# A change to a kernel

A Trainium2 kernel in Tile. Each change is traced through the code before it is run; then its result is given, and at the end why.

## The inputs

From the reference program:

~~~python
D_MODEL = 1024
BATCH = 1
SEQ = 1024
DEPTH = 1
N_HEADS = 16
HEAD_DIM = D_MODEL // N_HEADS
D_ATTN = N_HEADS * HEAD_DIM
BLOCK_Q = 128
SB_SCALE = HEAD_DIM ** -0.5
POOL_WINDOWS = (2, 4, 8, 16)
N_POOL_GROUPS = len(POOL_WINDOWS)
D_POOL = D_MODEL
POOL_GROUP_DIM = D_POOL // N_POOL_GROUPS
SPLITS = (D_ATTN, D_ATTN, D_ATTN, D_ATTN, D_POOL, D_POOL, D_MODEL, D_MODEL)
IN_COLS = sum(SPLITS)
EPS = 1e-6
kernel_name = "hybrid_stickbreak_pool_block"
_drawn_inputs = setup_inputs
def setup_inputs(seed: int = 0) -> dict:
    key = jax.random.key(seed)
    ks = jax.random.split(key, 13)
    f32 = jnp.float32
    nrm = lambda k, shape, s: jax.random.normal(k, shape, f32) * s
    return {
        "x": nrm(ks[0], (BATCH, SEQ, D_MODEL), 1.0),
        "c": nrm(ks[1], (BATCH, D_MODEL), 1.0),
        "norm_gain": 1.0 + nrm(ks[2], (DEPTH, D_MODEL), 0.05),
        "w_ada": nrm(ks[3], (DEPTH, D_MODEL, 3 * D_MODEL), 0.5 * D_MODEL ** -0.5),
        "b_ada": nrm(ks[4], (DEPTH, 3 * D_MODEL), 0.01),
        "w_in": nrm(ks[5], (DEPTH, D_MODEL, IN_COLS), D_MODEL ** -0.5),
        "pool_w": nrm(ks[6], (DEPTH, N_POOL_GROUPS, POOL_GROUP_DIM, POOL_GROUP_DIM), POOL_GROUP_DIM ** -0.5),
        "pool_scale": 1.0 + nrm(ks[7], (DEPTH, D_POOL), 0.1),
        "w_branch_a": nrm(ks[8], (DEPTH, D_ATTN, D_MODEL), D_ATTN ** -0.5),
        "w_branch_b": nrm(ks[9], (DEPTH, D_POOL, D_MODEL), D_POOL ** -0.5),
        "w_out": nrm(ks[10], (DEPTH, D_MODEL, D_MODEL), D_MODEL ** -0.5),
        "final_gain": 1.0 + nrm(ks[11], (D_MODEL,), 0.05),
    }
def setup_inputs(seed=0):
    import zlib
    import numpy as np
    out = dict(_drawn_inputs(seed))
    spreads = {}
    factors = {'norm_gain': 5.294, 'b_ada': 8.0, 'pool_scale': 5.329}
    for name, (base, spread) in spreads.items():
        noise = np.random.default_rng([zlib.crc32(name.encode()), seed]).standard_normal(out[name].shape)
        drawn = base * np.exp(spread * noise) if base else spread * noise
        out[name] = __import__('jax').numpy.asarray(drawn.astype(out[name].dtype))
    for name, factor in factors.items():
        out[name] = (out[name] * factor).astype(out[name].dtype)
    return out
~~~

## The kernel

This version passes the check below.

~~~python
from contextlib import ExitStack
import concourse.bass as bass
import concourse.tile as tile
from concourse import mybir
from concourse._compat import with_exitstack
from concourse.masks import make_identity
F32 = mybir.dt.float32
F32R = mybir.dt.float32r
AF = mybir.ActivationFunctionType
ALU = mybir.AluOpType
PSUM = bass.MemoryType.PSUM
P = 128
D = 1024
S = 1024
KB = D // P
NP = 8
QUANTA = (56, 56, 56, 56, 56, 56, 56, 52)
MA_AT = (6, 12, 18, 24, 24, 24, 24, 24)
HD = 64
EPS = 1e-6
WINDOWS = (2, 4, 8, 16)
CQ, CK, CV, CZA, CU, CZB, CMA, CMB = (8 * i for i in range(8))
@with_exitstack
def block_kernel(ctx, tc, a, out):
    nc = tc.nc
    v, act, gp = nc.vector, nc.scalar, nc.gpsimd
    def pool(name, **kw):
        return tc.tile_pool(name=name, bufs=1, reuse_waits="tile", **kw)
    const = ctx.enter_context(pool("const"))
    big = ctx.enter_context(pool("big"))
    wts = ctx.enter_context(pool("wts"))
    dram = ctx.enter_context(tc.tile_pool(name="dram", bufs=1, space=bass.MemoryType.DRAM))
    psp = ctx.enter_context(tc.tile_pool(name="psp", bufs=2, space=PSUM))
    def bank(tag, name):
        return psp.tile([P, 512], F32, tag=tag, name=name)
    ga_d = dram.tile([NP, P, 2, S], F32, name="ga_d")
    sa_d = dram.tile([KB, P, S], F32, name="sa_d")
    g_d = dram.tile([1, D], F32, name="g_d")
    v_d = dram.tile([8, P, D], F32, name="v_d")
    sb_d = dram.tile([KB, P, S], F32, name="sb_d")
    mb_d = dram.tile([KB, P, S], F32, name="mb_d")
    ident = const.tile([P, P], F32, name="ident")
    make_identity(nc, ident)
    ones = const.tile([P, P], F32, name="ones")
    gp.memset(ones, 1.0)
    mhalf = const.tile([P, 8], F32, name="mhalf")
    gp.memset(mhalf, -0.5)
    vecs = const.tile([P, 40], F32, name="vecs")
    nc.sync.dma_start(vecs, a["vecs"])
    c_v, gain_v, psc_v = vecs[:, 0:8], vecs[:, 8:16], vecs[:, 16:24]
    bada_v = vecs[:, 24:40]
    pinned = [False]
    def order(op):
        def issue(*args, **kw):
            ins = op(*args, **kw)
            if pinned[0]:
                tc.keep_in_program_order(ins)
        return issue
    mm = order(nc.tensor.matmul)
    def transpose(dst, src):
        order(nc.tensor.transpose)(dst, src, ident)
    def split(src, shape, pl, tag, bufs, hi_eng, lo_eng, name):
        hl = pl.tile([shape[0], 2] + list(shape[1:]), F32R, tag=tag, bufs=bufs, name=name)
        hi, lo = hl[:, 0], hl[:, 1]
        copy_to(hi_eng, hi, src)
        lo_eng.tensor_tensor(lo, src, hi.bitcast(F32), op=ALU.subtract)
        return hi, lo
    def copy_to(eng, dst, src):
        if eng is act:
            act.copy(dst, src)
        elif eng is gp:
            gp.tensor_scalar(dst, src, 1.0, 0.0, op0=ALU.mult, op1=ALU.add)
        else:
            v.tensor_copy(dst, src)
    def load_w(src, name, hi_eng, lo_eng):
        raw = wts.tile([P, KB, P], F32, tag="raw", bufs=2, name=name + "_raw")
        nc.sync.dma_start(raw.rearrange("p k c -> p (k c)"), src)
        return split(raw, [P, KB, P], wts, "whl", 2, hi_eng, lo_eng, name)
    def mm3(ps, whl, mhl, kbs, mov, first=True, last=True):
        (wh, wl), (mh, ml) = whl, mhl
        n = len(kbs)
        for i, kb in enumerate(kbs):
            for j, (w, m) in enumerate(((wh, mh), (wh, ml), (wl, mh))):
                mm(
                    ps, w[:, kb], mov(m, kb),
                    start=first and i == 0 and j == 0, stop=last and i == n - 1 and j == 2,
                )
    hT = big.tile([P, 2, KB, S], F32R, tag="hm", bufs=1, name="hT")
    h_hi, h_lo = hT[:, 0], hT[:, 1]
    def hmov(sh):
        return lambda m, kb: m[:, kb, sh * 512:sh * 512 + 512]
    def project(ct, name, use, he, le):
        whl = load_w(a["w_in"][ct], name, he, le)
        for sh in range(2):
            ps = bank("pj", f"{name}_{sh}")
            mm3(ps, whl, (h_hi, h_lo), range(KB), hmov(sh))
            use(sh, ps)
    def sigmoid_out(pl, bufs, dst, name):
        def use(sh, ps):
            sg = pl.tile([P, 512], F32, tag="sg", bufs=bufs, name=f"{name}_sg{sh}")
            act.activation(sg, ps, AF.Sigmoid)
            act.dma_start(dst[:, sh * 512:sh * 512 + 512], sg)
        return use
    early = ExitStack()
    first = early.enter_context(pool("first"))
    with pool("init") as init:
        sig = const.tile([P, 8], F32, name="csig")
        act.activation(sig, c_v, AF.Sigmoid)
        sc = const.tile([P, 8], F32, name="csilu")
        v.tensor_mul(sc, c_v, sig)
        affb = const.tile([P, 8], F32, name="affb")
        v.scalar_tensor_tensor(affb, bada_v[:, 8:16], 1.0, gain_v, ALU.add, ALU.mult)
        mod = [init.tile([P, 2], F32, name=f"mod{kb}") for kb in range(KB)]
        xs = [init.tile([P, D], F32, name=f"x{sb}") for sb in range(4)]
        def load(dst, src):
            tc.keep_in_program_order(nc.sync.dma_start(dst, src))
        def load_x(sb):
            if sb in (4, 6):
                pr = init.tile([P, 2, D], F32, tag="wa", bufs=3, name=f"x{sb}")
                xs.extend([pr[:, 0], pr[:, 1]])
            load(xs[sb], a["x"][sb * P:(sb + 1) * P, :])
        def norm_x(sb):
            st = init.tile([P, 4], F32, tag="st", bufs=4, name=f"st{sb}")
            junk = init.tile([P, D], F32, tag="junk", bufs=1, name=f"junk{sb}")
            act.activation(junk, xs[sb], AF.Square, accum_out=st[:, 0:1])
            gp.tensor_scalar(st[:, 1:2], st[:, 0:1], 1.0 / D, EPS, op0=ALU.mult, op1=ALU.add)
            gp.tensor_tensor(st[:, 2:3], st[:, 1:2], mhalf[:, 0:1], op=ALU.pow)
            v.tensor_scalar_mul(xs[sb], xs[sb], st[:, 2:3])
        was = {}
        def load_mod(kb, parts=1):
            was[kb] = init.tile([P, KB, 2 * P], F32, tag="wa", bufs=3, name=f"wa{kb}")
            n = KB // parts
            for i in range(parts):
                load(was[kb][:, i * n:i * n + n].rearrange("p k c -> p (k c)"), a["w_mod"][kb][:, i * n * 2 * P:(i + 1) * n * 2 * P])
        def modulation(kb):
            if kb == KB:
                return
            wa = was.pop(kb)
            nv = KB if kb < NA else 6
            acc = init.tile([P, 2 * P], F32, tag="acc", bufs=2, name=f"acc{kb}")
            v.tensor_scalar_mul(acc, wa[:, 0], sc[:, 0:1])
            for k in range(1, nv):
                v.scalar_tensor_tensor(acc, wa[:, k], sc[:, k:k + 1], acc, ALU.mult, ALU.add)
            parts = [acc]
            for k in range(nv, KB):
                acg = init.tile([P, 2 * P], F32, tag="acg", bufs=2, name=f"acg{kb}_{k}")
                gp.tensor_scalar_mul(acg, wa[:, k], sc[:, k:k + 1])
                parts.insert(0, acg)
            mps = bank("av", f"mps{kb}")
            for i in range(2):
                for k, part in enumerate(parts):
                    mm(mps[:, i:i + 1], part[:, i * P:(i + 1) * P], ones[:, 0:1], start=k == 0, stop=k == len(parts) - 1)
            order(act.activation)(mod[kb][:, 0:1], mps[:, 0:1], AF.Identity, bias=bada_v[:, kb:kb + 1])
            order(act.activation)(mod[kb][:, 1:2], mps[:, 1:2], AF.Identity, bias=affb[:, kb:kb + 1], scale=gain_v[:, kb:kb + 1])
        xts = {}
        def turn_x(sh, kb):
            pt = xts[sh, kb] = bank("tr", f"xt{sh}_{kb}")
            for i in range(4):
                transpose(pt[:, i * P:(i + 1) * P], xs[4 * sh + i][:, kb * P:(kb + 1) * P])
        def make_h(sh, kb, lo_eng):
            hf = init.tile([P, 512], F32, tag="hf", bufs=3, name=f"hf{sh}_{kb}")
            order(act.activation)(hf, xts.pop((sh, kb)), AF.Identity, bias=mod[kb][:, 0:1], scale=mod[kb][:, 1:2])
            sl = slice(sh * 512, sh * 512 + 512)
            order(act.copy)(h_hi[:, kb, sl], hf)
            lo_eng.tensor_sub(h_lo[:, kb, sl], hf, h_hi[:, kb, sl].bitcast(F32))
        NA = 6
        tags = ("pj", "pj", "z", "z", "av", "tr")
        def first_w(i):
            raw = wts.tile([P, KB, P], F32, tag="raw", bufs=2, name=f"wmb{i}_raw")
            load(raw.rearrange("p k c -> p (k c)"), a["w_in"][CMB + i])
            pl, tag, n = (first, "whl0", NA) if i < NA else (wts, "whl", 2)
            hl = pl.tile([P, 2, KB, P], F32R, tag=tag, bufs=n, name=f"wmb{i}")
            order(act.copy)(hl[:, 0], raw)
            gp.tensor_sub(hl[:, 1], raw, hl[:, 0].bitcast(F32))
            return hl[:, 0], hl[:, 1]
        use = [sigmoid_out(first, 3, sb_d[i], f"mb{i}") for i in range(KB)]
        load_mod(0, 2)
        for sb in range(4):
            load_x(sb)
            norm_x(sb)
        whl, accs = [], [bank(t, f"mba{i}") for i, t in enumerate(tags)]
        h = (h_hi, h_lo)
        pinned[0] = True
        for kb in range(KB + 1):
            kp, sl = kb - 1, slice(0, 512)
            for kind in ("wm" if kb == 0 else "mw"):
                if kind == "m" and kb + 1 < KB:
                    load_mod(kb + 1)
                if kind == "w" and kb < NA:
                    whl.append(first_w(kb))
            todo = [(i, k) for i in range(min(kb, NA)) for k in range(0 if i == kp else kp, kb)]
            for n, (i, k) in enumerate(todo):
                if n == 1:
                    modulation(kb)
                mm(accs[i], whl[i][0][:, k], h_hi[:, k, sl], start=k == 0, stop=False)
                mm(accs[i], whl[i][1][:, k], h_hi[:, k, sl], start=False, stop=False)
            if len(todo) < 2:
                modulation(kb)
            for i, k in todo:
                mm(accs[i], whl[i][0][:, k], h_lo[:, k, sl], start=False, stop=k == KB - 1)
            if kb < KB:
                if kb == 0:
                    turn_x(0, 0)
                make_h(0, kb, gp)
                if kb + 1 < KB:
                    turn_x(0, kb + 1)
        pinned[0] = False
        for i in range(NA, KB):
            whl.append(first_w(i))
        for sb in range(4, 8):
            load_x(sb)
        for i in range(NA):
            use[i](0, accs[i])
        for sb in range(4, 8):
            norm_x(sb)
        for i in range(NA, KB):
            ps = bank("pj", f"mb{i}_0")
            mm3(ps, whl[i], h, range(KB), hmov(0))
            use[i](0, ps)
        for kb in range(KB):
            turn_x(1, kb)
            make_h(1, kb, v)
    with pool("vp") as vp:
        def load_wv(hf, k2):
            raw = wts.tile([P, 2, 512], F32, tag="raw", bufs=2, name=f"wv{hf}_{k2}_raw")
            nc.sync.dma_start(raw.rearrange("p k c -> p (k c)"), a["w_v"][hf, k2])
            return split(raw, [P, 2, 512], vp, "wv", 6, act, v, f"wv{hf}_{k2}")
        wv = [[load_wv(0, k2) for k2 in range(4)]]
        for i in reversed(range(KB)):
            ps = bank("pj", f"mb{i}_1")
            mm3(ps, whl[i], h, range(KB), hmov(1))
            use[i](1, ps)
        for hf in range(2):
            if hf == 0:
                wv.append([load_wv(1, k2) for k2 in range(4)])
            for sb in range(8):
                ss = slice(sb * P, (sb + 1) * P)
                ps = bank("pj", f"v{sb}_{hf}")
                for kb in range(KB):
                    hh, hl = h_hi[:, kb, ss], h_lo[:, kb, ss]
                    wh, wl = (w[:, kb % 2] for w in wv[hf][kb // 2])
                    for n, (l, w) in enumerate(((hh, wh), (hh, wl), (hl, wh))):
                        mm(ps, l, w, start=kb == 0 and n == 0, stop=kb == KB - 1 and n == 2)
                vo = vp.tile([P, 512], F32, tag="vo", bufs=3, name=f"vo{sb}_{hf}")
                act.copy(vo, ps)
                nc.sync.dma_start(v_d[sb][:, hf * 512:hf * 512 + 512], vo)
    early.close()
    with pool("pb") as pb:
        invn = pb.tile([P, 16], F32, name="invn")
        for j in range(16):
            gp.memset(invn[:, j:j + 1], 1.0 / (16 - j))
        gb = pb.tile([P, 2, KB, S], F32R, name="gb")
        for g, win in enumerate(WINDOWS):
            dhl = []
            for cb in range(2):
                j = 2 * g + cb
                u = pb.tile([P, S + 16], F32, tag="u", bufs=2, name=f"u{j}")
                v.memset(u[:, S:], 0.0)
                project(CU + j, f"wu{j}", lambda sh, ps: act.copy(u[:, sh * 512:sh * 512 + 512], ps), v, gp)
                cur, n, step = u, S + 16, 1
                while step < win:
                    nxt = pb.tile([P, S + 16], F32, tag="win", bufs=2, name=f"win{j}_{step}")
                    n -= step
                    v.tensor_add(nxt[:, :n], cur[:, :n], cur[:, step:step + n])
                    cur, step = nxt, 2 * step
                t0 = S - win + 1
                d = pb.tile([P, S], F32, tag="win", bufs=2, name=f"d{j}")
                v.scalar_tensor_tensor(d[:, :t0], cur[:, :t0], 1.0 / win, u[:, :t0], ALU.mult, ALU.subtract)
                tl = pb.tile([P, 16], F32, tag="tl", bufs=2, name=f"tl{j}")
                v.tensor_mul(tl[:, :win - 1], cur[:, t0:S], invn[:, 16 - win + 1:])
                v.tensor_sub(d[:, t0:], tl[:, :win - 1], u[:, t0:S])
                dhl.append(split(d, [P, S], pb, "dhl", 3, v, v, f"dhl{j}"))
            praw = wts.tile([P, 2, 256], F32, tag="raw", bufs=2, name=f"praw{g}")
            nc.sync.dma_start(praw, a["pool_w"][g].rearrange("(k p) d -> p k d", p=P))
            ph, pl_ = split(praw, [P, 2, 256], pb, "phl", 1, v, v, f"phl{g}")
            for ob in range(2):
                j = 2 * g + ob
                zs = [pb.tile([P, 512], F32, tag="zs", bufs=3, name=f"zs{j}_{sh}") for sh in range(2)]
                def silu(sh, ps):
                    act.activation(zs[sh], ps, AF.Sigmoid)
                    v.tensor_mul(zs[sh], ps, zs[sh])
                project(CZB + j, f"wzb{j}", silu, v, gp)
                for sh in range(2):
                    sl = slice(sh * 512, sh * 512 + 512)
                    ps = bank("tr", f"pool{j}_{sh}")
                    for cb in range(2):
                        (dh, dl) = dhl[cb]
                        oc = slice(ob * P, ob * P + P)
                        for i, (w, m) in enumerate(((ph, dh), (ph, dl), (pl_, dh))):
                            mm(ps, w[:, cb, oc], m[:, sl], start=cb == 0 and i == 0, stop=cb == 1 and i == 2)
                    z = zs[sh]
                    v.scalar_tensor_tensor(z, ps, psc_v[:, j:j + 1], z, ALU.mult, ALU.mult)
                    act.copy(gb[:, 0, j, sl], z)
                    v.tensor_sub(gb[:, 1, j, sl], z, gb[:, 0, j, sl].bitcast(F32))
        gacc, bg = (pb.tile([P, S + 16], F32, tag="u", bufs=2, name=n)[:, :D] for n in ("gacc", "bg"))
        nc.sync.dma_start(bg, a["b_gate"].broadcast_to([P, D]))
        for j in range(KB):
            sm = [pb.tile([P, 512], F32, tag="zs", bufs=3, name=f"sm{j}_{sh}") for sh in range(2)]
            for sh in range(2):
                nc.sync.dma_start(sm[sh], sb_d[j][:, sh * 512:sh * 512 + 512])
            whl = load_w(a["w_branch_b"][j], f"wb{j}", v, gp)
            wg = wts.tile([P, D], F32, tag="raw", bufs=2, name=f"wg{j}")
            nc.sync.dma_start(wg, a["w_gate"][j * P:(j + 1) * P, :])
            if j == 0:
                v.tensor_scalar_mul(gacc, wg, sc[:, 0:1])
            else:
                v.scalar_tensor_tensor(gacc, wg, sc[:, j:j + 1], gacc, ALU.mult, ALU.add)
            for sh in range(2):
                ps = bank("pj", f"pb{j}_{sh}")
                mm3(ps, whl, (gb[:, 0], gb[:, 1]), range(KB), hmov(sh))
                v.tensor_mul(sm[sh], ps, sm[sh])
                nc.sync.dma_start(mb_d[j][:, sh * 512:sh * 512 + 512], sm[sh])
        for hf in range(2):
            sl = slice(hf * 512, hf * 512 + 512)
            ps = bank("z", f"gate{hf}")
            mm(ps, ones, gacc[:, sl], start=True, stop=True)
            v.tensor_add(bg[:, sl], ps, bg[:, sl])
        nc.sync.dma_start(g_d, bg[0:1, :])
    with pool("at") as at:
        pair = {}
        def pair_tiles(p):
            pair[p] = dict(
                q=[at.tile([P, S], F32R, tag=f"q{h}", bufs=2, name=f"q{p}_{h}") for h in range(2)],
                kh=at.tile([P, 2, S], F32R, tag="kh", bufs=2, name=f"kh{p}"),
                kl=at.tile([P, S], F32R, tag="kl", bufs=2, name=f"kl{p}"),
                vv=at.tile([P, 8, 2, 2, HD], F32R, tag="vv", bufs=2, name=f"vv{p}"),
                za=at.tile([P, S], F32, tag="za", bufs=2, name=f"za{p}"),
            )
            return pair[p]
        def half(h):
            return slice(64 * h, 64 * h + 64)
        def use_q(p, sh, ps):
            qs, sl = pair[p]["q"], slice(sh * 512, sh * 512 + 512)
            for h in range(2):
                r, o = half(h), half(1 - h)
                act.copy(qs[h][r, sl], ps[r])
                v.tensor_sub(qs[h][o, sl], ps[r], qs[h][r, sl].bitcast(F32))
        def use_k(p, sh, ps):
            kh, kl, sl = pair[p]["kh"], pair[p]["kl"], slice(sh * 512, sh * 512 + 512)
            for h in range(2):
                r, o = half(h), half(1 - h)
                act.copy(kh[r, h, sl], ps[r])
                v.tensor_sub(kl[r, sl], ps[r], kh[r, h, sl].bitcast(F32))
                nc.sync.dma_start(kh[o, h, sl].bitcast(F32), kh[r, h, sl].bitcast(F32))
        def load_v(p):
            vr = wts.tile([P, 8, 2, HD], F32, tag="raw", bufs=2, name=f"vr{p}")
            nc.sync.dma_start(vr.rearrange("p b h d -> p b (h d)"), v_d[:, :, p * P:(p + 1) * P].rearrange("b p c -> p b c"))
            hi, lo = (pair[p]["vv"][:, :, :, i, :] for i in range(2))
            act.copy(hi, vr)
            gp.tensor_sub(lo, vr, hi.bitcast(F32))
        def use_za(p, sh, ps):
            z = pair[p]["za"][:, sh * 512:sh * 512 + 512]
            act.activation(z, ps, AF.Sigmoid)
            v.tensor_mul(z, ps, z)
        def projections():
            todo = []
            for p in range(NP):
                todo += [(CQ + p, p, use_q), (CK + p, p, use_k), (CZA + p, p, use_za)]
            at_ = MA_AT
            for j in range(KB):
                todo.insert(at_[j] + j, (CMA + j, j, None))
            ws = {}
            def load(i):
                if i < len(todo) and i not in ws:
                    ct = todo[i][0]
                    ws[i] = load_w(a["w_in"][ct], f"w{ct}", v, gp)
            for i, (ct, p, use) in enumerate(todo):
                load(i)
                load(i + 1)
                if use is use_q:
                    pair_tiles(p)
                if use is use_za:
                    load_v(p)
                if use is None:
                    out_ = sigmoid_out(wts, 1, sa_d[p], f"ma{p}")
                for sh in range(2):
                    ps = bank("pj", f"p{ct}_{sh}")
                    for kb in range(KB):
                        wh, wl = ws[i]
                        for n, (w, m) in enumerate(((wh, h_hi), (wh, h_lo), (wl, h_hi))):
                            mm(ps, w[:, kb], m[:, kb, sh * 512:sh * 512 + 512], start=kb == 0 and n == 0, stop=kb == KB - 1 and n == 2)
                        if kb < KB - 1:
                            yield (ct, sh, kb)
                    if use is None:
                        out_(sh, ps)
                    else:
                        use(p, sh, ps)
                    yield (ct, sh, KB - 1)
                del ws[i]
        unit_rows = {}
        def z_items(u):
            p, h, t = u
            st = pair[p]
            r = half(h)
            rows = unit_rows[u] = []
            for qb in (2 * t, 2 * t + 1):
                n0 = qb * P
                W = S - n0
                om = at.tile([P, S], F32, tag="om", bufs=2, name=f"om{p}_{h}_{qb}")
                be = at.tile([P, S], F32, tag="be", bufs=6, name=f"be{p}_{h}_{qb}")
                nch = (W + 511) // 512
                b0 = 0
                for i in range(nch):
                    n = -(-((W - b0) // P) // (nch - i)) * P
                    zp = bank("z", f"z{p}_{h}_{qb}_{i}")
                    ks, qsl = slice(n0 + b0, n0 + b0 + n), slice(n0, n0 + P)
                    mm(zp[:, :n], st["q"][h][:, qsl], st["kh"][:, h, ks], start=True, stop=False)
                    mm(zp[:, :n], st["q"][h][r, qsl], st["kl"][r, ks], start=False, stop=True)
                    act.activation(om[:, b0:b0 + n], zp[:, :n], AF.Sigmoid, scale=-0.125)
                    act.activation(be[:, b0:b0 + n], zp[:, :n], AF.Sigmoid, scale=0.125)
                    b0 += n
                    if i == 0:
                        for tl, fill in ((om, 1.0), (be, 0.0)):
                            gp.affine_select(out=tl[:, :P], in_=tl[:, :P], pattern=[[1, P]], compare_op=ALU.is_gt, fill=fill, base=0, channel_multiplier=-1)
                    if i == nch - 1:
                        v.tensor_tensor_scan(om[:, :W], om[:, :W], om[:, :W], 1.0, ALU.mult, ALU.min)
                        v.tensor_mul(be[:, 1:W], be[:, 1:W], om[:, :W - 1])
                        rows.append(be)
                    yield
        def av_items(u):
            p, h, t = u
            st, rows, r = pair[p], unit_rows.pop(u), half(h)
            vv, za = st["vv"], st["za"]
            k0 = 2 * t
            av = bank("av", f"av{p}_{h}_{t}").rearrange("p (a q) -> p a q", a=2)
            def turn(kp):
                pt = bank("tr", f"wt{p}_{h}_{t}_{kp}")
                blocks, off = [], 0
                for kb in (2 * kp, 2 * kp + 1):
                    qn = min(2, kb - k0 + 1)
                    for i in range(qn):
                        col = (kb - k0 - i) * P
                        transpose(pt[:, off + i * P:off + (i + 1) * P], rows[i][:, col:col + P])
                    blocks.append((kb, off, qn * P))
                    off += qn * P
                wt = at.tile([P, 2, 512], F32R, tag="wt", bufs=3, name=f"wt{p}_{h}_{t}_{kp}")
                act.copy(wt[:, 0, :off], pt[:, :off])
                v.tensor_sub(wt[:, 1, :off], pt[:, :off], wt[:, 0, :off].bitcast(F32))
                return wt, blocks if kp > t else blocks[::-1]
            def product(wt, blocks, first, last):
                for j, (kb, o, n) in enumerate(blocks):
                    mm(av[:, :, :n], vv[:, kb, h].rearrange("p a d -> p (a d)"), wt[:, :, o:o + n],
                       start=first and j == 0, stop=last and j == 1)
            waiting, done = [], 0
            for kp in range(t, 4):
                waiting.append(turn(kp))
                yield
                if len(waiting) == 2:
                    product(*waiting.pop(0), done == 0, False)
                    done += 1
                    yield
            product(*waiting[0], done == 0, True)
            sl = slice(t * 256, t * 256 + 256)
            tp = at.tile([P, 2, 256], F32, tag="tp", bufs=2, name=f"tp{p}_{h}_{t}")
            act.copy(tp[r, 0], av[64:128, 0])
            act.copy(tp[r, 1], av[0:64, 1])
            v.tensor_add(tp[r, 0], av[0:64, 0], tp[r, 0])
            gp.tensor_add(tp[r, 0], tp[r, 0], tp[r, 1])
            gp.tensor_mul(tp[r, 0], tp[r, 0], za[r, sl])
            gs = at.tile([P, 2, 256], F32R, tag="gs", bufs=2, name=f"gs{p}_{h}_{t}")
            act.copy(gs[r, 0], tp[r, 0])
            v.tensor_sub(gs[r, 1], tp[r, 0], gs[r, 0].bitcast(F32))
            nc.sync.dma_start(ga_d[p][r, :, sl], gs[r].bitcast(F32))
            if (h, t) == (1, 3):
                del pair[p]
            yield
        units = [(p, h, t) for p in range(NP) for h in range(2) for t in range(4)]
        proj = projections()
        def fill(n):
            for _ in range(n):
                if next(proj, None) is None:
                    return
        def n_z(u):
            return 4 if u[2] < 2 else 2
        def n_av(u):
            return 2 * (4 - u[2])
        def step(zu, au, quanta):
            gens = [(g, n) for g, n in ((zu and (z_items(zu), n_z(zu))) or (None, 0), (au and (av_items(au), n_av(au))) or (None, 0)) if n]
            order = sorted((((i + 0.5) / n, k) for k, (g, n) in enumerate(gens) for i in range(n)))
            done = 0
            for i, (_, k) in enumerate(order):
                next(gens[k][0])
                upto = quanta * (i + 1) // len(order)
                fill(upto - done)
                done = upto
            for g, _ in gens:
                assert next(g, None) is None
        fill(32)
        pinned[0] = True
        step(units[0], None, 8)
        step(units[1], None, 8)
        share = {0: 28, 1: 14, 2: 18, 3: 12}
        for p in range(NP):
            acc_, used, tot = 0, 0, QUANTA[p]
            for h in range(2):
                for t in range(4):
                    i = p * 8 + h * 4 + t
                    acc_ += share[t]
                    upto = tot * acc_ // 144
                    step(units[i + 2] if i + 2 < len(units) else None, units[i], upto - used)
                    used = upto
        pinned[0] = False
    with pool("fin") as fin:
        NK = 20
        def k4(shape, name, dt=F32):
            return fin.tile(shape, dt, tag="k4", bufs=NK, name=name)
        def load_ga(sh):
            ga = []
            for p in range(NP):
                g_ = k4([P, 2, 512], f"ga{sh}_{p}", F32R)
                nc.sync.dma_start(g_.bitcast(F32), ga_d[p][:, :, sh * 512:sh * 512 + 512])
                ga.append(g_)
            return ga
        def load_wo(kb):
            wr = fin.tile([P, D], F32, tag="wor", bufs=2, name=f"wor{kb}")
            nc.sync.dma_start(wr, a["w_out"][kb * P:(kb + 1) * P, :])
            act.copy(wo[:, 0, kb], wr)
            gp.tensor_sub(wo[:, 1, kb], wr, wo[:, 0, kb].bitcast(F32))
        ga = load_ga(0)
        fill(10000)
        bg = fin.tile([P, D], F32, name="bg")
        nc.sync.dma_start(bg, g_d.broadcast_to([P, D]))
        fg = fin.tile([P, D], F32, name="fg")
        nc.sync.dma_start(fg, a["final_gain"].broadcast_to([P, D]))
        wo = big.tile([P, 2, KB, D], F32R, tag="hm", bufs=1, name="wo")
        for sh in range(2):
            sl = slice(sh * 512, sh * 512 + 512)
            ms = []
            for j in range(KB):
                whl = load_w(a["w_branch_a"][j], f"wa{sh}_{j}", act, v)
                s_ = fin.tile([P, 512], F32, tag="s_", bufs=2, name=f"s{sh}_{j}")
                nc.sync.dma_start(s_, sa_d[j][:, sl])
                m_ = fin.tile([P, 512], F32, tag="m_", bufs=2, name=f"m{sh}_{j}")
                nc.sync.dma_start(m_, mb_d[j][:, sl])
                ps = bank("pj", f"pa{sh}_{j}")
                n = 0
                for p in range(NP):
                    for w, m in ((whl[0], ga[p][:, 0]), (whl[0], ga[p][:, 1]), (whl[1], ga[p][:, 0])):
                        mm(ps, w[:, p], m, start=n == 0, stop=n == 23)
                        n += 1
                v.tensor_mul(s_, ps, s_)
                v.tensor_add(m_, m_, s_)
                ms.append(split(m_, [P, 512], fin, "k4", NK, v, v, f"mhl{sh}_{j}"))
                if sh == 0:
                    load_wo(j)
            if sh == 0:
                ga = load_ga(1)
            for i in range(4):
                sb = 4 * sh + i
                ss = slice(i * P, (i + 1) * P)
                y = fin.tile([P, D], F32, tag="y", bufs=2, name=f"y{sb}")
                nc.sync.dma_start(y, a["x"][sb * P:(sb + 1) * P, :])
                q = fin.tile([P, 8], F32, tag="qq", bufs=2, name=f"qq{sb}")
                for hf in range(2):
                    cl = slice(hf * 512, hf * 512 + 512)
                    ps = bank(("z", "av", "tr")[(2 * sb + hf) % 3], f"o{sb}_{hf}")
                    n = 0
                    for kb in range(KB):
                        mh, ml = ms[kb][0][:, ss], ms[kb][1][:, ss]
                        for l, w in ((mh, wo[:, 0, kb, cl]), (mh, wo[:, 1, kb, cl]), (ml, wo[:, 0, kb, cl])):
                            mm(ps, l, w, start=n == 0, stop=n == 23)
                            n += 1
                    t_ = fin.tile([P, 512], F32, tag="t_", bufs=2, name=f"t{sb}_{hf}")
                    v.tensor_mul(t_, ps, bg[:, cl])
                    v.tensor_add(y[:, cl], y[:, cl], t_)
                    act.activation(t_, y[:, cl], AF.Square, accum_out=q[:, hf:hf + 1])
                    if hf == 0:
                        gp.tensor_scalar(q[:, 2:3], q[:, 0:1], 1.0 / D, EPS, op0=ALU.mult, op1=ALU.add)
                v.scalar_tensor_tensor(q[:, 3:4], q[:, 1:2], 1.0 / D, q[:, 2:3], ALU.mult, ALU.add)
                gp.tensor_tensor(q[:, 4:5], q[:, 3:4], mhalf[:, 0:1], op=ALU.pow)
                for hf in range(2):
                    cl = slice(hf * 512, hf * 512 + 512)
                    v.scalar_tensor_tensor(y[:, cl], y[:, cl], q[:, 4:5], fg[:, cl], ALU.mult, ALU.mult)
                    nc.sync.dma_start(out[sb * P:(sb + 1) * P, cl], y[:, cl])
def kernel(x, c, norm_gain, w_ada, b_ada, w_in, pool_w, pool_scale,
           w_branch_a, w_branch_b, w_out, final_gain):
    import numpy as np
    import concourse.bacc as bacc
    from concourse.bass_utils import run_bass_kernel_spmd
    def cols(t):
        return np.asarray(t).reshape(-1, P).T
    def col_tiles(w):
        w = np.asarray(w)
        k, n = w.shape
        t = w.reshape(k // P, P, n // P, P).transpose(2, 1, 0, 3)
        return np.ascontiguousarray(t).reshape(n // P, P, k)
    b = np.asarray(b_ada)[0]
    wm = np.asarray(w_ada)[0]
    w_mod = wm[:, :2 * D].reshape(KB, P, 2, KB, P).transpose(3, 1, 0, 2, 4)
    b_mod = cols(b[:2 * D])
    w_v = np.asarray(w_in)[0][:, 2 * D:3 * D].reshape(4, 2, P, 2, 512).transpose(3, 0, 2, 1, 4)
    arrays = {
        "x": np.ascontiguousarray(np.asarray(x)[0, ::-1]),
        "vecs": np.ascontiguousarray(np.concatenate(
            [cols(np.asarray(c)[0]), cols(np.asarray(norm_gain)[0]), cols(np.asarray(pool_scale)[0]), b_mod], axis=1)),
        "b_gate": np.ascontiguousarray(b[2 * D:][None]),
        "final_gain": np.ascontiguousarray(np.asarray(final_gain)[None]),
        "w_mod": np.ascontiguousarray(w_mod).reshape(KB, P, 2 * D),
        "w_gate": np.ascontiguousarray(wm[:, 2 * D:]),
        "w_in": col_tiles(np.asarray(w_in)[0]),
        "w_v": np.ascontiguousarray(w_v).reshape(2, 4, P, D),
        "pool_w": np.ascontiguousarray(np.asarray(pool_w)[0]),
        "w_branch_a": col_tiles(np.asarray(w_branch_a)[0]),
        "w_branch_b": col_tiles(np.asarray(w_branch_b)[0]),
        "w_out": np.ascontiguousarray(np.asarray(w_out)[0]),
    }
    nc = bacc.Bacc("TRN2", target_bir_lowering=False, num_devices=1, dynamic_dma_scratch_size=2048)
    aps = {k: nc.dram_tensor(f"in_{k}", t.shape, F32, kind="ExternalInput").ap() for k, t in arrays.items()}
    out = nc.dram_tensor("out_y", (S, D), F32, kind="ExternalOutput").ap()
    with tile.TileContext(nc, schedule_with_timeline_sim=True) as tc:
        block_kernel(tc, aps, out)
    r = run_bass_kernel_spmd(nc, [{f"in_{k}": t for k, t in arrays.items()}], core_ids=[0])
    y = np.asarray(r.results[0]["out_y"])
    return np.ascontiguousarray(y[::-1])[None]
~~~

## The check

Each version is built for the chip and then run in the instruction-level simulator with its race detector on. The run must end, and the outputs must be finite and agree with the reference within bounds. A version can fail by a data race, a semaphore race, a deadlock, NaN or inf, wrong values, a read of memory that it has not written, or a refusal by the build. The simulator fills memory that was never written with NaN and refuses most reads of bytes that still belong to an earlier tile. Tile gives a tile its slot at its first write; tiles of one tag take their slots in the order in which the code first writes them, while other ready work may be reordered; a deadlock over slots is found when the kernel is built.

## Change 1, to the kernel above

~~~diff
--- before.py
+++ after.py
@@ -16,6 +16,12 @@
 NP = 8
 QUANTA = (56, 56, 56, 56, 56, 56, 56, 52)
 MA_AT = (6, 12, 18, 24, 24, 24, 24, 24)
+MOVED = (0, 1)
+T_ORDER = (0, 2, 1, 3)
+LEAD = {0: 4, 1: 4, 2: 2, 3: 2}
+NBE = (3, 4)
+SHARE = (18, 18, 18, 18)
+SKEW = 2
 HD = 64
 EPS = 1e-6
 WINDOWS = (2, 4, 8, 16)
@@ -393,11 +399,17 @@
             st = pair[p]
             r = half(h)
             rows = unit_rows[u] = []
+            if t in MOVED:
+                nr = 32 * (15 - 4 * t)
+                turned = at.tile([P, 4, 480], F32, tag="turned", bufs=1, name=f"turned{p}_{h}_{t}")
             for qb in (2 * t, 2 * t + 1):
                 n0 = qb * P
                 W = S - n0
                 om = at.tile([P, S], F32, tag="om", bufs=2, name=f"om{p}_{h}_{qb}")
-                be = at.tile([P, S], F32, tag="be", bufs=6, name=f"be{p}_{h}_{qb}")
+                if t in MOVED:
+                    be = at.tile([P, S], F32, tag="be", bufs=NBE[0], name=f"be{p}_{h}_{qb}")
+                else:
+                    be = at.tile([P, S - 256 * min(set(range(4)) - set(MOVED))], F32, tag="be_", bufs=NBE[1], name=f"be{p}_{h}_{qb}")
                 nch = (W + 511) // 512
                 b0 = 0
                 for i in range(nch):
@@ -415,15 +427,36 @@
                     if i == nch - 1:
                         v.tensor_tensor_scan(om[:, :W], om[:, :W], om[:, :W], 1.0, ALU.mult, ALU.min)
                         v.tensor_mul(be[:, 1:W], be[:, 1:W], om[:, :W - 1])
-                        rows.append(be)
+                        if t in MOVED:
+                            b1 = qb - 2 * t
+                            dst = turned[:, :, :nr].rearrange("p j (b c) -> p b j c", c=32)[:, b1::2]
+                            v.transpose(dst, be[:, :W].rearrange("p (b j c) -> p b j c", j=4, c=32))
+                        else:
+                            rows.append(be)
                     yield
+            if t in MOVED:
+                wm = at.tile([P, 4, 480], F32, tag="moved", bufs=2, name=f"moved{p}_{h}_{t}")
+                for i in range(4):
+                    for j in range(4):
+                        nc.sync.dma_start(wm[32 * j:32 * j + 32, i, :nr], turned[32 * i:32 * i + 32, j, :nr])
+                rows.append(wm)
         def av_items(u):
             p, h, t = u
             st, rows, r = pair[p], unit_rows.pop(u), half(h)
             vv, za = st["vv"], st["za"]
             k0 = 2 * t
             av = bank("av", f"av{p}_{h}_{t}").rearrange("p (a q) -> p a q", a=2)
+            def take(kp):
+                off, n = (0, 96) if kp == t else (96 + 128 * (kp - t - 1), 128)
+                wm = rows[0]
+                wt = at.tile([P, 2, 4, 128], F32R, tag="wt", bufs=2, name=f"wt{p}_{h}_{t}_{kp}")
+                act.copy(wt[:, 0, :, :n], wm[:, :, off:off + n])
+                lo_eng = gp if (kp - t) % 2 == 0 else v
+                lo_eng.tensor_sub(wt[:, 1, :, :n], wm[:, :, off:off + n], wt[:, 0, :, :n].bitcast(F32))
+                return wt, [(k0 + 1, 32, 64), (k0, 0, 32)] if kp == t else [(2 * kp, 0, 64), (2 * kp + 1, 64, 64)]
             def turn(kp):
+                if t in MOVED:
+                    return take(kp)
                 pt = bank("tr", f"wt{p}_{h}_{t}_{kp}")
                 blocks, off = [], 0
                 for kb in (2 * kp, 2 * kp + 1):
@@ -433,12 +466,16 @@
                         transpose(pt[:, off + i * P:off + (i + 1) * P], rows[i][:, col:col + P])
                     blocks.append((kb, off, qn * P))
                     off += qn * P
-                wt = at.tile([P, 2, 512], F32R, tag="wt", bufs=3, name=f"wt{p}_{h}_{t}_{kp}")
+                wt = at.tile([P, 2, 512], F32R, tag="wt", bufs=2, name=f"wt{p}_{h}_{t}_{kp}")
                 act.copy(wt[:, 0, :off], pt[:, :off])
                 v.tensor_sub(wt[:, 1, :off], pt[:, :off], wt[:, 0, :off].bitcast(F32))
                 return wt, blocks if kp > t else blocks[::-1]
             def product(wt, blocks, first, last):
                 for j, (kb, o, n) in enumerate(blocks):
+                    if t in MOVED:
+                        mm(av.rearrange("p a (i c) -> p a i c", i=4)[:, :, :, 64 - n:], vv[:, kb, h].rearrange("p a d -> p (a d)"), wt[:, :, :, o:o + n],
+                           start=first and j == 0, stop=last and j == 1)
+                        continue
                     mm(av[:, :, :n], vv[:, kb, h].rearrange("p a d -> p (a d)"), wt[:, :, o:o + n],
                        start=first and j == 0, stop=last and j == 1)
             waiting, done = [], 0
@@ -452,9 +489,18 @@
             product(*waiting[0], done == 0, True)
             sl = slice(t * 256, t * 256 + 256)
             tp = at.tile([P, 2, 256], F32, tag="tp", bufs=2, name=f"tp{p}_{h}_{t}")
-            act.copy(tp[r, 0], av[64:128, 0])
-            act.copy(tp[r, 1], av[0:64, 1])
-            v.tensor_add(tp[r, 0], av[0:64, 0], tp[r, 0])
+            def q_order(x):
+                if t in MOVED:
+                    return [x.rearrange("p (i b c) -> p b i c", i=4, b=2)[:, 1 - b] for b in range(2)]
+                return [x]
+            def to(x):
+                return [x[:, b * P:b * P + P].rearrange("p (i c) -> p i c", i=4) for b in range(2)] if t in MOVED else [x]
+            for d_, s_ in zip(to(tp[r, 0]), q_order(av[64:128, 0])):
+                act.copy(d_, s_)
+            for d_, s_ in zip(to(tp[r, 1]), q_order(av[0:64, 1])):
+                act.copy(d_, s_)
+            for d_, s_ in zip(to(tp[r, 0]), q_order(av[0:64, 0])):
+                v.tensor_add(d_, s_, d_)
             gp.tensor_add(tp[r, 0], tp[r, 0], tp[r, 1])
             gp.tensor_mul(tp[r, 0], tp[r, 0], za[r, sl])
             gs = at.tile([P, 2, 256], F32R, tag="gs", bufs=2, name=f"gs{p}_{h}_{t}")
@@ -464,7 +510,10 @@
             if (h, t) == (1, 3):
                 del pair[p]
             yield
-        units = [(p, h, t) for p in range(NP) for h in range(2) for t in range(4)]
+        units = [(p, h, t) for p in range(NP) for h in range(2) for t in T_ORDER]
+        ahead = {}
+        for i, u in enumerate(units):
+            ahead.setdefault(i - LEAD[u[2]], []).append(u)
         proj = projections()
         def fill(n):
             for _ in range(n):
@@ -474,9 +523,11 @@
             return 4 if u[2] < 2 else 2
         def n_av(u):
             return 2 * (4 - u[2])
-        def step(zu, au, quanta):
-            gens = [(g, n) for g, n in ((zu and (z_items(zu), n_z(zu))) or (None, 0), (au and (av_items(au), n_av(au))) or (None, 0)) if n]
-            order = sorted((((i + 0.5) / n, k) for k, (g, n) in enumerate(gens) for i in range(n)))
+        def step(zus, au, quanta):
+            gens = [(z_items(zu), n_z(zu)) for zu in zus]
+            if au:
+                gens.append((av_items(au), n_av(au)))
+            order = sorted(((i + 0.5) / n, k) for k, (g, n) in enumerate(gens) for i in range(n))
             done = 0
             for i, (_, k) in enumerate(order):
                 next(gens[k][0])
@@ -487,17 +538,18 @@
                 assert next(g, None) is None
         fill(32)
         pinned[0] = True
-        step(units[0], None, 8)
-        step(units[1], None, 8)
-        share = {0: 28, 1: 14, 2: 18, 3: 12}
+        early_ = sorted(s_ for s_ in ahead if s_ < 0)
+        for n, s_ in enumerate(early_):
+            step(ahead[s_], None, 16 * (n + 1) // len(early_) - 16 * n // len(early_))
+        tot_share = 2 * sum(SHARE)
         for p in range(NP):
             acc_, used, tot = 0, 0, QUANTA[p]
             for h in range(2):
                 for t in range(4):
                     i = p * 8 + h * 4 + t
-                    acc_ += share[t]
-                    upto = tot * acc_ // 144
-                    step(units[i + 2] if i + 2 < len(units) else None, units[i], upto - used)
+                    acc_ += SHARE[t] + (SKEW if h == 0 else -SKEW)
+                    upto = tot * acc_ // tot_share
+                    step(ahead.get(i, []), units[i], upto - used)
                     used = upto
         pinned[0] = False
     with pool("fin") as fin:
~~~

### Trace

1. The hunks, in order.
   - Constants: MOVED, T_ORDER, LEAD, NBE, SHARE and SKEW are new. QUANTA and MA_AT stay.
   - z_items: new tag "turned" (1 slot). "be" goes from 6 to 3 slots, "be_" gets 4 slots of 512 columns, and a `v.transpose` is added.
   - z_items end: tag "moved" (2 slots) and 16 DMAs per moved unit.
   - av_items: `take` reads "moved" and writes "wt", which now has 2 slots. The product and the evacuation of `av` use reordered columns.
   - units: T_ORDER is applied and `ahead` replaces the fixed distance of two.
   - step and the driver loop: a list of z units, and new shares of projection quanta.

2. Shapes of the transpose. At t=0, nr = 480, so b has 15 entries. b1=0 takes 0,2..14, which is 8, and W=1024 gives 8. b1=1 takes 7, and W=896 gives 7. At t=1, nr = 352, so 11 entries: 6 for W=768 and 5 for W=640. All agree.

3. Contents. VectorE transposes 32x32 blocks, as the Trainium skill's VectorE page states. So turned[32i+c, j, 32s+c'] = be[32i+c', 128b+32j+c]. The DMA puts this at wm[32j+c, i, 32s+c'], which has the key on the partition and the query as 32i+c'. All 16 (i,j) pairs are written over :nr. Each DMA keeps its partitions in dim 0.

4. Does `take` select the right slots? Relative key block m holds slot 2m-1 for the second query block and slot 2m for the first. kp=t takes slots 0..2: (k0, 0, 32) and (k0+1, 32, 64). kp=t+1 starts at 96, which is slot 3. The last at t=0 ends at 352+128=480, and at t=1 it ends at 224+128=352=nr. This closes.

5. Product. With n=64 the output is [P,2,4,64], 512 columns in one bank. The n=32 output goes to c=32..63, the first query block. The starting matmul is (k0+1, 32, 64), so it covers the whole bank before the half-width one accumulates. `q_order` takes index 1-b, so b=0 reads c=32..63, and `to` writes columns b*128+32i+c. The order is right, and only ScalarE and VectorE read PSUM. `gp` reads wm and wt, in SBUF.

6. Is there space? Bytes per partition:
   - at: q 16384, kh 16384, kl 8192, vv 16384, za 8192, om 8192, tp 4096, gs 4096, giving 81920. Adding be 12288, be_ 8192, turned 7680, moved 15360 and wt 8192 gives 133632.
   - big 65536.
   - wts: raw 8192, whl 16384, sg 2048, giving 26624.
   - const: 512+512+32+160+32+32+32 = 1312.
   The total is 227104. The active size is 229376, and less the scratch of 2048 that is 227328. It fits by at most 224 bytes.

7. Schedule of z units. Even units (t 0 or 1) lead by 4 and odd ones by 2. Early steps are -4:[u0], -2:[u2], -1:[u1]. Then step 0 makes u4, step 1 u3, step 2 u6, step 3 u5 and step 4 u8. Every av unit has its rows before its step. `unit_rows` and the "moved" tag hold at most two finished units in the even sequence. At step 2, u6's first write of "moved" follows the read of u0 in step 0. The live "be_" tiles stay at four or fewer.

8. u8 is the first unit of pair 1 and is now made at step 4 instead of step 6. Are its q, kh and kl emitted by then? Each projection item yields 16 quanta, and `use` runs with the eighth of each half. `fill(32)` finishes Q0 and K0. The early steps fill 5+5+6=16, total 48. In p=0, after four steps acc_=80 and 56*80//144=31, total 79. K1 ends at 80 and its first half at 72.

9. Inside step 4: quanta are 56*96//144-31 = 6, over 12 entries. The sorted keys start av 0.0625, z 0.125, av 0.1875, av 0.3125, z 0.375. The first z item reads kh columns 0:512, written at quantum 72. After entry 1 the fill is 6*2//12=1, total 80, so K1 is complete. The second z item, reading 512:1024, comes after it. Pair 1 closes, by one quantum.

10. Does pair 2 close too? `todo.insert(at_[j] + j, ...)` with MA_AT[0]=6 places MA0 after pair 1. Quanta: pair 0 to 48, pair 1 to 96, MA0 to 112, Q2 to 128, K2 first half to 136, K2 second half to 144. u16 has t=0 and LEAD 4, so `ahead[12]` makes it at p=1, h=1, t=0. The total at that point is 48+56+31=135.

11. Step 12 in detail. Entry 0 is av, followed by a fill of 6*1//12=0. Entry 1 runs `next` on z_items(u16). `pair[2]` exists, since pair_tiles ran at the start of Q2, and q is written. The item issues
   `mm(zp[:, :n], st["q"][h][:, qsl], st["kh"][:, h, ks], start=True, stop=False)`
   with ks = 0:512. The only writers of kh2 are `act.copy(kh[r, h, sl], ps[r])` and the DMA in use_k, and the first runs with quantum 136. The read is emitted at 135, so nothing has written kh2 or kl2 under that tile.

12. It gets worse for the second half. The second z item is entry 4, and the fill after entry 3 is 6*4//12=2, total 137. It reads kh2 columns 512:1024, which are written at 144. The later matching points are 247 against a need of 256 and 359 against 368. Under the old lead, step 14 of p=1 had 48+56+44=148, above 144, so the count matches the passing code.

13. Could ordering repair it? Dependencies follow the order of the code. A read before any write of its tile has no producer to wait for, and the later use_k write would be ordered after the read. The earlier slot contents belong to kh0 or are unbacked. The printed lines show no other writer.

14. Weighing. The data movement, column order and space all close. The certain fault is that pair 2's keys are read before the code writes them, on every schedule. The forecast is a read of an unwritten tile. A build that instead holds the read for a slot that only the later write gives would show as a deadlock, which is the lesser possibility.

Verdict before the run: it reads memory that it has not written, or goes out of bounds (chance of passing: 5 in 100).

### Result

The version read memory that it had not written, or went out of bounds.

~~~text
RuntimeError: Attempt to read data for sbuf tensor kh2_4517 (id: 439) accessed memory that's potentially conflicting with
  - kh0_3255 (line 330, id: 302)
~~~

## Trying a fix

Steps 10 to 12 found this fault. kh2 in the message is pair 2's key tile and kh0 the tile whose bytes still stand there; u16 reads at quantum 135, K2 writes from 136. Step 12's points 247 and 359 carry the same slip, so MA1 and MA2 move too.

~~~diff
--- before.py
+++ after.py
@@ -16,5 +16,5 @@
 NP = 8
 QUANTA = (56, 56, 56, 56, 56, 56, 56, 52)
-MA_AT = (6, 12, 18, 24, 24, 24, 24, 24)
+MA_AT = (8, 14, 20, 24, 24, 24, 24, 24)
 MOVED = (0, 1)
 T_ORDER = (0, 2, 1, 3)
~~~

MA0, MA1 and MA2 now follow K2, K4 and K6, which end at 128, 240 and 352, before 135, 247 and 359. Odd pairs end K at 192, 304 and 416, while the second z item finds 193, 305 and 417. ZA2, ZA4 and ZA6 still end at 160, 272 and 384. Q2 is first written at 104, after pair 0's last z unit in step 5, so the slots free. Space is unchanged; hidden wrong values remain a risk. Chance of passing: 87 in 100.

The patched version passed the check.

The pass confirms that the moved MA items let K0 to K7 be written before their reads, on the simulator; the patched version was not run on a chip. It cures the fault and gives up no part of the change: MA0, MA1 and MA2 merely come two items later. K1, K3, K5 and K7 still close by one quantum, so `QUANTA`, `SHARE` or `LEAD` cannot be changed without a recount. MA1 and MA2 were not tested apart.

## Why change 1 failed

The deciding rule follows from the check's description, by which a tile gets its slot at its first write and most reads of an earlier tile's bytes are refused, together with step 13's point that dependencies follow the order of the code: a tile must be written before its read is emitted. Before the change the lead of two units protected these lines. A chip would be harmed too, since the matmul is issued ahead of the writes and would take stale keys.

The trace in hindsight. The forecast was right, with the right cause. Steps 10 and 11 decided it, and a recount confirms 148 under the old lead and the total of 227104 bytes. Step 12's later points mix two items: 247 and 359 are the counts at the first z item, which needs 248 and 360, while the second z item comes at 249 and 361 against 256 and 368. Pairs 4 and 6 fail either way, and the patched version moves MA1 and MA2 for them.

Step 7's sentence "u6's first write of "moved" follows the read of u0 in step 0" is true, but it does not show that the slot is free. With two slots u4 reuses u0's and u6 reuses u2's, which is read in step 2 before u6's write is emitted.

The result settles step 14's doubt between an unwritten read and a deadlock: the build finished and the simulator refused the read.

To carry over. When a change makes units earlier while their operands come from a generator advanced by quotas, count the quanta emitted at each unit's first read of each part of an operand against the quantum that writes that part. Do so for every pair, including those behind inserted work such as the MA projections.
